# A change to a kernel

A Trainium2 kernel in Tile for eight cores. Each change is traced through the code before it is run; then its result is given, and at the end why.

## The inputs

From the reference program:

~~~python
D_MODEL = 1024
BATCH = 1
SEQ = 256
DEPTH = 2
GRID_W = 64
CTX_LEN = 256
LN_EPS = 1e-5
HEAD_DIM = 64
N_HEADS_A = D_MODEL // (2 * HEAD_DIM)
V_DIM = 2 * HEAD_DIM
QK_W = N_HEADS_A * 2 * HEAD_DIM
V_W = N_HEADS_A * V_DIM
ATTN_OUT = V_W
ATTN_SCALE = HEAD_DIM ** -0.5
Q_BLOCK = 128
ROPE_BASE = 10000.0
ROPE_AXIS_PAIRS = HEAD_DIM // 4
CHUNK = 128
SGU_GROUPS = 4
SGU_W = D_MODEL // 2
SGU_GC = SGU_W // SGU_GROUPS
AB_IN = 2 * QK_W + V_W + 2 * SGU_W
AB_OUT = ATTN_OUT + SGU_W
AB_SPLITS = [QK_W, 2 * QK_W, 2 * QK_W + V_W, 2 * QK_W + V_W + SGU_W]
POOL_WINDOWS = (2, 4, 8, 16)
N_POOL_GROUPS = len(POOL_WINDOWS)
POOL_W = D_MODEL
POOL_GC = POOL_W // N_POOL_GROUPS
P_HEADS = 8
N_KEYS = 128
N_EXPERTS = N_KEYS * N_KEYS
P_TOPK = 16
D_KEY = 256
D_KEY_HALF = D_KEY // 2
PEER_BLOCK = 128
kernel_name = 'hybrid_diffattn_sgu_pool_peer_trunk'
~~~

The reference program's inputs, by name, type and shape, before any split over the cores:

~~~text
x: bfloat16 [1, 256, 1024]
c: bfloat16 [1, 1024]
ctx: bfloat16 [1, 256, 1024]
c_ctx: bfloat16 [1024]
ada_w: bfloat16 [2, 1024, 6144]
ada_b: bfloat16 [2, 6144]
ln_g: bfloat16 [2, 2, 1024]
ln_b: bfloat16 [2, 2, 1024]
ab_w_in: bfloat16 [1, 1024, 4096]
ab_w_out: bfloat16 [1, 1536, 1024]
diff_lam: bfloat16 [1, 4, 64]
diff_norm_g: bfloat16 [1, 128]
sgu_ln_g: bfloat16 [1, 512]
sgu_ln_b: bfloat16 [1, 512]
sgu_w: bfloat16 [1, 4, 128, 128]
sgu_b: bfloat16 [1, 4, 128]
pool_w_in: bfloat16 [1, 1024, 1024]
pool_w_grp: bfloat16 [1, 4, 256, 256]
pool_scale: bfloat16 [1, 1024]
pool_w_out: bfloat16 [1, 1024, 1024]
peer_wq: bfloat16 [2, 1024, 2048]
peer_keys: bfloat16 [2, 8, 2, 128, 128]
peer_u: bfloat16 [2, 16384, 1024]
peer_v: bfloat16 [2, 16384, 1024]
~~~

## The kernel

This version passes the check below. Parts that the changes do not touch are left out, as marked.

~~~python
import contextlib
import math
import numpy as np
import ml_dtypes
import concourse.bass as bass
from concourse import mybir
import concourse.kernels.custom_comms.mesh as mesh
BF = mybir.dt.bfloat16
F32 = mybir.dt.float32
U16 = mybir.dt.uint16
ACT = mybir.ActivationFunctionType
ALU = mybir.AluOpType
AX = mybir.AxisListType
RG = [list(range(8))]
ALPHA = 4.0 ** 0.25
EPS = 1e-5
LAM_INIT = 0.8 - 0.6 * math.exp(0.0)
NEG = -3.0e38
LN_EXP = "natural_log_exp_and_others"
GELU = "gelu_apprx_tanh_and_others"
def input_shard_spec():
    s8 = ("core_a", "core_b", "hbm")
# ... lines 23 to 33 left out
def _consts():
    bf = ml_dtypes.bfloat16
    rows = np.repeat(np.arange(4, dtype=np.float32), 64)
    cols = np.tile(np.arange(64, dtype=np.float32), 4)
# ... lines 38 to 63 left out
    iota = np.tile(np.arange(128, dtype=np.float32), (128, 1))
    def raw(a):
        return np.ascontiguousarray(a).view(np.uint16)
# ... lines 67 to 72 left out
def kernel(tc, ins, outs):
# ... lines 74 to 77 left out
    V, T, S, G = nc.vector, nc.tensor, nc.scalar, nc.gpsimd
    with contextlib.ExitStack() as st:
        P = st.enter_context(tc.sbuf_pool(name="main", bufs=1))
        W2 = st.enter_context(tc.sbuf_pool(name="work", bufs=2))
        PU = st.enter_context(tc.psum_pool(name="psU", bufs=3))
        PV = st.enter_context(tc.psum_pool(name="psV", bufs=3))
        PT = st.enter_context(tc.psum_pool(name="psT", bufs=2))
        st.enter_context(tc.manual_schedule())
        cnt = [0]
        def nm(s):
            cnt[0] += 1
            return "%s_%d" % (s, cnt[0])
        def sb(shape, dt, name, tag=None):
            return P.tile(shape, dt, name=nm(name), tag=tag or name)
        def wk(shape, dt, tag):
            return W2.tile(shape, dt, name=nm(tag), tag=tag)
        def pu(shape, dt=F32):
            return PU.tile(shape, dt, name=nm("pu"), tag="U")
        def pv(shape, dt=F32):
            return PV.tile(shape, dt, name=nm("pv"), tag="V")
        def pt(shape, dt=BF):
            return PT.tile(shape, dt, name=nm("pt"), tag="T")
        def evac(o, i, k):
            if k % 2 == 0:
                V.tensor_copy(o, i)
            else:
                S.copy(o, i)
        hist = []
        SYNC = mybir.DependencyInfo(mybir.DependencyClass.Sync, mybir.DependencyReason.DATA)
        def ld(o, i, after=None, depth=0):
            d = nc.sync.dma_start(o, i).ins
            if after is not None:
                tc.add_manual_dep(d, after.name, SYNC, reason="paced load")
# ... lines 111 to 113 left out
            if depth:
                acc = n
                for (pd, pn) in reversed(hist):
                    acc += pn
                    if acc > (depth << 18):
                        tc.add_manual_dep(d, pd.name, SYNC, reason="paced load")
# ... lines 120 to 122 left out
        def bc(ap, n, ax):
            sh = list(ap.shape)
            sh.insert(ax, n)
            return ap.unsqueeze(ax).to_broadcast(sh)
# ... lines 127 to 146 left out
        def tcols(rows, n, name):
            p = pt([128, n])
            T.transpose(p[:], rows, ident[0:n, 0:n])
            c = sb([128, n], F32, name)
            V.tensor_copy(c[:], p[:])
            return c
# ... lines 153 to 156 left out
        def warm(n):
            p = pt([128, 512], F32)
            for _ in range(n):
                T.matmul(p[:], wz[:, 0:128], wz[:], start=True, stop=True)
# ... lines 161 to 167 left out
        def ada(Aw, n, bias, ns, name, ps=None):
            pm = (ps or pv)([128, n, ns], F32)
            e = None
            for m in range(n):
                for k in range(8):
                    mm = T.matmul(pm[:, m, :], Aw[:, k, m * 128:(m + 1) * 128], sil[:, k, 0:ns], start=(k == 0), stop=(k == 7))
                    e = e or mm.ins
            src = sb([128, n, ns], F32, name + "s")
            V.tensor_tensor(src[:], pm[:], bc(bias, ns, 2), ALU.add)
            M = sb([128, 8, n * ns], F32, name)
            mesh.tile_mesh_allgather_device(tc, M[:], src[:].rearrange("p m s -> p (m s)"), "R p m -> S p R m", replica_groups=RG)
            return M[:].rearrange("p r (m s) -> p (r m) s", s=ns), e
# ... lines 180 to 220 left out
        def load_q(l):
            keys[l] = sb([128, 2, 128], BF, "keys%d" % l)
            ld(keys[l][:], ins["peer_keys"][l, 0].rearrange("h k d -> k h d"), depth=5)
            wq[l] = sb([128, 8, 256], BF, "wq%d" % l, "wq")
            for h in range(2):
                ld(wq[l][:, h * 4:h * 4 + 4], ins["peer_wq"][l].rearrange("(k p) n -> p k n", p=128)[:, h * 4:h * 4 + 4], depth=5)
# ... lines 227 to 241 left out
        def load_v0(ev):
            for i in range(12, 16):
                ld(R3[:, i], uview[0, :, i], after=zi["z"] if i == 12 else None, depth=4)
            for i in range(16):
                ld(vS[0][:, i], vview[0, :, i], after=ev if i == 0 else None, depth=4)
            for h in range(4):
                ld(A1[:, h * 2:h * 2 + 2], adv[1, :, h * 2:h * 2 + 2, bass.ds(pid * 768, 768)], depth=3)
            ld(pmb[:], dr["pool"][bass.ds(pid * 48, 48), :], depth=3)
            for k in range(8):
                ld(Wi[:, k], ins["pool_w_in"][0, k * 128:k * 128 + 128], depth=4)
            for g in range(4):
                ld(Wg[:, g], ins["pool_w_grp"][0, g].rearrange("(c p) n -> p c n", p=128), depth=4)
        fill = []
        late = []
        def F(n, eng=None, big=True):
            for _ in range(min(n, len(fill))):
                fill.pop(0)(eng, big)
        def queue_u(l, raw):
            uT[l] = sb([128, 16, 8, 128], BF, "uT_%d" % l, "uT")
            def chunk(i, eng, big):
                p = (pu if big else pt)([128, 8, 128], BF)
                for k in range(8):
                    T.transpose(p[:, k, :], raw[:, i, k * 128:(k + 1) * 128], ident)
                if eng == "later":
                    late.append(lambda e: evac(uT[l][:, i, :, :], p[:], e))
                else:
                    evac(uT[l][:, i, :, :], p[:], i if eng is None else eng)
            fill.extend([(lambda eng, big, i=i: chunk(i, eng, big)) for i in range(16)])
# ... lines 270 to 342 left out
        def fold(gi, sc, sh, name):
            A = sb([128, 8], F32, name + "A")
            B = sb([128, 8], F32, name + "B")
            s1 = wk([128, 8], F32, "fs")
            G.tensor_scalar(s1[:], sc, 1.0, None, ALU.add)
            G.tensor_tensor(A[:], lng[:, gi * 8:gi * 8 + 8], s1[:], ALU.mult)
            G.tensor_tensor(B[:], lnb[:, gi * 8:gi * 8 + 8], s1[:], ALU.mult)
            G.tensor_tensor(B[:], B[:], sh, ALU.add)
            return A[:], B[:]
# ... lines 352 to 355 left out
        Z = sb([128, 2, 2], F32, "Z")
        mx = sb([128, 4], F32, "mx")
        rz = sb([128, 2, 2], F32, "rz")
        def score(b, m):
            pS = pu([128, 512])
            T.matmul(pS[:], qT[m * 64:m * 64 + 64, b * 128:b * 128 + 128], kT[m * 64:m * 64 + 64, :], start=True, stop=True)
            c = b * 2 + m
            V.tensor_reduce(mx[:, c:c + 1], pS[:], AX.X, ALU.max)
            V.tensor_scalar(mx[:, c:c + 1], mx[:, c:c + 1], -0.125, None, ALU.mult)
            S.activation(asc[:, c], pS[:], ACT.Exp, bias=mx[:, c:c + 1], scale=0.125, accum_out=Z[:, b, m:m + 1])
# ... lines 366 to 373 left out
        def tr(b, m, eng):
            c = b * 2 + m
            pT = pt([128, 4, 128]) if b == 0 else pu([128, 4, 128], BF)
            for jj in range(4):
                T.transpose(pT[:, jj, :], asc[:, c, jj * 128:(jj + 1) * 128], ident)
            aT = asc[:, 4 + c].rearrange("p (j n) -> p j n", j=4)
            if eng == 0:
                V.tensor_copy(aT, pT[:])
            else:
                S.copy(aT, pT[:])
        def pv_mm(b, m):
            c = b * 2 + m
            if m == 0:
                po[b] = pv([128, 2, 128])
            aT = asc[:, 4 + c].rearrange("p (j n) -> p j n", j=4)
            for jj in range(4):
                T.matmul(po[b][:, m, :], aT[:, jj, :], vv[:, jj, :], start=(jj == 0), stop=(jj == 3))
        def combine(b):
            V.reciprocal(rz[:, b], Z[:, b])
            V.tensor_tensor(rz[:, b, 1:2], rz[:, b, 1:2], lam[:], ALU.mult)
            V.tensor_scalar(o32[:, b, 1], po[b][:, 1, :], rz[:, b, 1:2], None, ALU.mult)
            V.scalar_tensor_tensor(o32[:, b, 0], po[b][:, 0, :], rz[:, b, 0:1], o32[:, b, 1], ALU.mult, ALU.subtract)
            S.activation(sqj[:], o32[:, b, 0], ACT.Square, accum_out=ssq[:, b:b + 1])
            S.activation(rst[:, b:b + 1], ssq[:, b:b + 1], ACT.Ln, bias=epst[:], scale=1.0 / 128)
            S.activation(rst[:, b:b + 1], rst[:, b:b + 1], ACT.Exp, scale=-0.5)
        ao = sb([128, 2, 128], BF, "ao")
        def att_out(b):
            V.tensor_scalar(ao[:, b], o32[:, b, 0], rst[:, b:b + 1], None, ALU.mult)
            pT = pt([128, 4, 2, 16])
            T.transpose(pT[:].rearrange("p s b t -> p (s b t)"), ao[:, b], ident)
            V.tensor_scalar(aoT[:].rearrange("p b s t -> p s b t")[:, b * 4:b * 4 + 4], pT[:], ng8[:, 0:1], None, ALU.mult)
# ... lines 405 to 472 left out
        def window(b, lo, n):
            v = pf[:, b]
            return bass.AP(v.tensor, v.offset + lo * 8, [list(v.ap[0]), [128, 8], [1, n * 8]])
        def exchange(i, b, stream, n):
            yr = sb([128, 8, 256], BF, "yr", "H")[:].rearrange("p r f -> p (r f)")
            o = yr[:, 0:n * 64].rearrange("p (r f) -> p r f", r=8)
            mesh.tile_mesh_alltoall_device(tc, o, i, replica_groups=RG, stream=stream)
            cur[b] = o
        def rscatter(o, i, stream):
            mesh.tile_mesh_einops_device(tc, o, i, reduce="R p S f -> S p f", op=ALU.add, replica_groups=RG, stream=stream)
# ... lines 483 to 527 left out
        def bcv(ap, n):
            return ap.unsqueeze(1).to_broadcast([128, n, 8])
        def psum8(n, res):
            py = pv([128, n, 8], F32)
            o = py[:].rearrange("p t k -> p (t k)")
            T.matmul(o, aI[:], res.rearrange("p t k -> p (t k)"), start=True, stop=False)
            def rest(part):
                for rr in range(8):
                    T.matmul(o, ident, part[:, rr, :], start=False, stop=(rr == 7))
                return py[:]
            return rest
        def zsum(res, y, lo, hi):
            z = zz[:, 0, lo:hi]
            V.scalar_tensor_tensor(z, res, ALPHA, y, ALU.mult, ALU.add)
            return z
        def flush(*eng):
            for e in eng:
                if late:
                    late.pop(0)(e)
# ... lines 547 to 568 left out
        def gather(name):
            H = sb([128, 8, 8, 32], BF, name, "H")
            mesh.tile_mesh_allgather_device(tc, H[:].rearrange("p r k t -> p r (k t)"), ho[:].rearrange("p k t -> p (k t)"), "R p f -> S p R f", replica_groups=RG, stream=2)
            return [H[:, :, :, 0:16], H[:, :, :, 16:32]]
        def residual(g, b, x, cut):
            def wide(v):
                return v.unsqueeze(1).unsqueeze(1).to_broadcast([128, 2, 16, 8])
            w = flat32(xg)
            G.tensor_tensor(w, cut(zc), wide(g), ALU.mult)
            G.tensor_tensor(w, w, cut(rsd).unsqueeze(3).to_broadcast([128, 2, 16, 8]), ALU.mult)
            G.tensor_tensor(x, w, wide(b), ALU.add)
        def flat32(x):
            return x[:, 0:32].rearrange("p (c t) k -> p c t k" if len(x.shape) == 3 else "p (c t) -> p c t", c=2)
        def own48(x):
            return x[:].rearrange("p (c t) k -> p c t k" if len(x.shape) == 3 else "p (c t) -> p c t", c=3)[:, 0:3:2]
        keysT = [None, None]
        def prep_keys(l):
            p = pt([128, 2, 128])
            for h in range(2):
                T.transpose(p[:, h, :], keys[l][:, h, :], ident)
            keysT[l] = sb([128, 2, 128], BF, "keysT%d" % l)
            V.tensor_copy(keysT[l][:], p[:])
# ... lines 591 to 602 left out
        RECT = ((0, 2, 16, 0), (2, 8, 5, 32), (8, 16, 1, 62))
        def scores(l, H):
            pq = pv([128, 2, 128])
            for h in range(2):
                for k in range(8):
                    T.matmul(pq[:, h, :].rearrange("p (r t) -> p r t", r=8), wq[l][:, k, h * 128:h * 128 + 128], H[:, :, k, :], start=(k == 0), stop=(k == 7))
            q = wk([128, 2, 128], BF, "q")
            S.copy(q[:], pq[:])
            F(1, 1)
            s = pv([128, 2, 128])
            for h in range(2):
                T.matmul(s[:, h, :], q[:, h, :], keysT[l][:, h, :], start=True, stop=True)
            return s
        def topk_a(s):
# ... lines 617 to 625 left out
            X = wk([128, 70], F32, "X")
# ... lines 627 to 635 left out
        def topk_b(part):
# ... lines 637 to 655 left out
            Y = wk([128, 70], F32, "Y")
# ... lines 657 to 669 left out
            PK = wk([128, 3, 16], BF, "PK")
# ... lines 671 to 675 left out
        def send_picks(PK, b):
            pk = pt([48, 128])
            T.transpose(pk[:], PK[:].rearrange("p x k -> p (x k)"), ident)
            ss = wk([48, 128], BF, "ss")
            S.copy(ss[:], pk[:])
            sd = wk([128, 3, 16], BF, "sd")
            mesh.tile_mesh_alltoall_device(tc, sd[:], ss[:], "R (x k) (S t) -> S (R k) x t", sizes={"k": 16}, replica_groups=RG, stream=b)
            return sd
        def onehots(sd, b, st):
            if b == 0:
                st["oh"] = sb([128, 16, 1024], BF, "oh", "R3")
            ohv = st["oh"][:].rearrange("p (a c) d -> p a (c d)", c=2)
            Bo = ohv[:, 2 * b].rearrange("p (j t) -> p j t", t=16)
            Ao = ohv[:, 2 * b + 1].rearrange("p (j t) -> p j t", t=16)
            sh = [128, 128, 16]
            V.tensor_tensor(Bo, iotaE[:], sd[:, 1, :].unsqueeze(1).to_broadcast(sh), ALU.is_equal)
            V.tensor_tensor(Ao, iotaE[:], sd[:, 0, :].unsqueeze(1).to_broadcast(sh), ALU.is_equal)
            V.tensor_tensor(Ao, Ao, sd[:, 2, :].unsqueeze(1).to_broadcast(sh), ALU.mult)
            return Ao, Bo
        def gates(Ao, Bo, b, steps):
            GT = sb([128, 128, 16], BF, "GT%d" % b, "wo_" if b else "GT")
            for t4 in range(4):
                next(steps, None)
                pG = pv([128, 4, 128])
                for tt in range(4):
                    T.matmul(pG[:, tt, :], Bo[:, :, t4 * 4 + tt], Ao[:, :, t4 * 4 + tt], start=True, stop=True)
                S.copy(GT[:, :, t4 * 4:t4 * 4 + 4].rearrange("p i t -> p t i"), pG[:])
            Gd = wk([128, 8, 256], BF, "Gd")
            mesh.tile_mesh_alltoall_device(tc, Gd[:], GT[:].rearrange("p (S i) t -> p S (i t)", S=8), replica_groups=RG, stream=b)
            return Gd
        def weigh(act, Gd, b):
            for i4 in range(4):
                a = act[:, b, i4 * 4:i4 * 4 + 4, :].rearrange("p i (r t) -> p i r t", r=8)
                g = Gd[:].rearrange("p r (i t) -> p i r t", i=16)[:, i4 * 4:i4 * 4 + 4]
                w = V.tensor_tensor(a, a, g, ALU.mult).ins
            return w
        def peer(l, H, res, gate, mid, pre_v, norm0, win):
            act = sb([128, 2, 16, 128], BF, "actp", "act")
            st = {}
            pend = []
            def usteps(c):
                b, i4 = divmod(c, 4)
                p = pu([128, 4, 128])
                for ii in range(4):
                    for k in range(8):
                        T.matmul(p[:, ii, :].rearrange("p (r t) -> p r t", r=8), uT[l][:, i4 * 4 + ii, k, :], H[b][:, :, k, :], start=(k == 0), stop=(k == 7))
                    yield
                pend.append((p, b, i4))
            def umm(c):
                for _ in usteps(c):
                    pass
            def ugelu(n):
                for _ in range(n):
                    p, b, i4 = pend.pop(0)
                    S.activation(act[:, b, i4 * 4:i4 * 4 + 4, :], p[:], ACT.Gelu_apprx_tanh)
            s0 = scores(l, H[0])
            s1 = scores(l, H[1])
            A0 = topk_a(s0)
            F(1, 1)
            umm(0)
            A1 = topk_a(s1)
            F(16, 1)
            S.preload_act_table_set(GELU)
            ugelu(1)
            umm(1)
            ugelu(1)
            PK0 = topk_b(A0)
            umm(2)
            ugelu(1)
            sd0 = send_picks(PK0, 0)
            PK1 = topk_b(A1)
            umm(3)
            ugelu(1)
            sd1 = send_picks(PK1, 1)
            umm(4)
            ugelu(1)
            umm(5)
            ugelu(1)
            Ao, Bo = onehots(sd0, 0, st)
            steps = usteps(6)
            Gd0 = gates(Ao, Bo, 0, steps)
            for _ in steps:
                pass
            ugelu(1)
            Ao, Bo = onehots(sd1, 1, st)
            steps = usteps(7)
            Gd1 = gates(Ao, Bo, 1, steps)
            for _ in steps:
                pass
            ugelu(1)
            S.preload_act_table_set(LN_EXP)
            w0 = weigh(act, Gd0, 0)
            mid(w0)
            weigh(act, Gd1, 1)
            pre_v()
            out_half([((lambda d, i=i: vS[l][:, i, d * 128:d * 128 + 128]), act[:, 0, i, :]) for i in range(16)], gate, 0, lambda: None, win)
            def hook():
                n = win[0][1]
                norm0(res[:, 0:n], rs[:, 0:n * 8].rearrange("p (t k) -> p t k", k=8), n)
            if l:
                return act, hook
            out_half([((lambda d, i=i: vS[l][:, i, d * 128:d * 128 + 128]), act[:, 1, i, :]) for i in range(16)], gate, 1, hook, win)
        def mix_norm(z, f, nf, first, second):
            first()
            ev = norm(z, 0, 32, f[0], f[1], ho[:].rearrange("p k t -> p t k"), second)
            H = gather("H")
            flush(1, 0, 1)
            nf(ev)
            return H
        st2 = {}
        HE = sb([128, 10, 128], BF, "HE")
        he = sb([128, 128], BF, "he")
        def fill0(ev):
            residual(lng[:, 0:8], lnb[:, 0:8], own48(res48), flat32)
            G.tensor_copy(he[:].rearrange("p (c t k) -> p c t k", c=2, k=8), res48[:].rearrange("p (c t) k -> p c t k", c=6)[:, 0:6:5])
            G.memset(HE[:, 0], 0.0)
            G.memset(HE[:, 9], 0.0)
            G.memset(pf[:, 0, 136:144], 0.0)
            G.memset(pf[:, 1, 0:8], 0.0)
            mesh.tile_mesh_allgather_device(tc, HE[:, 1:9], he[:], "R p f -> S p R f", replica_groups=RG, stream=2)
            G.tensor_copy(res48[:, 16:24].rearrange("p t k -> p (t k)"), HE[:, bass.ds(pidg + 2, 1), 0:64].rearrange("p o f -> p (o f)"))
            G.tensor_copy(res48[:, 24:32].rearrange("p t k -> p (t k)"), HE[:, bass.ds(pidg, 1), 64:128].rearrange("p o f -> p (o f)"))
            load_v0(ev)
            F(6)
        H = mix_norm(more(cur[None]), f0, fill0, lambda: F(1, "later"), lambda: F(2, "later"))
        def mod1():
            M1_, _ = ada(A1, 6, bA[:, 6:12], 1, "M1", pt)
            M1 = st2["M1"] = M1_[:, :, 0]
            st2["f1"] = fold(1, M1[:, 8:16], M1[:, 0:8], "f1")
            st2["f2"] = fold(2, M1[:, 32:40], M1[:, 24:32], "f2")
        def load_u1(w0):
            u1 = sb([128, 16, 1024], BF, "u1", "R3")
            queue_u(1, u1)
            for i in range(12):
                ld(u1[:, i], uview[1, :, i], after=w0 if i == 0 else None, depth=3)
            Wo = st2["Wo"] = sb([128, 16, 1024], BF, "Wo", "R2")
            for k in range(8):
                ld(Wo[:, k], ins["pool_w_out"][0, k * 128:k * 128 + 128], depth=4)
            for i in range(12, 16):
                ld(u1[:, i], uview[1, :, i], depth=4)
            load_q(1)
            ld(Wo[:, 8, 0:128], dr["bd"][:], depth=4)
        def load_v1(lo, hi, after):
            if lo == 0:
                vS[1] = sb([128, 16, 1024], BF, "vS1", "R4")
            for i in range(lo, hi):
                ld(vS[1][:, i], vview[1, :, i], after=after if i == lo else None, depth=4)
        hp = sb([128, 8, 48], BF, "hp")
        def centre(z, b):
            lo, hi = b * 24, b * 24 + 24
            V.tensor_reduce(s2[:, 0, lo:hi], z, AX.X, ALU.add)
            S.activation(zz[:, 1, lo:hi], z, ACT.Square)
            if b:
                F(1, "later")
            pm = pt([128, 24], F32)
            T.matmul(pm[:], ones[:], s2[:, 0, lo:hi], start=True, stop=True)
            if b:
                F(2, "later")
            V.tensor_copy(msb[:, lo:hi], pm[:])
            V.tensor_tensor(zc[:, lo:hi], z, bc(msb[:, lo:hi], 8, 2), ALU.subtract)
            V.tensor_tensor(hp[:, :, lo:hi].rearrange("p k t -> p t k"), zc[:, lo:hi], bcv(st2["f1"][0], 24), ALU.mult)
            V.tensor_reduce(s2[:, 1, lo:hi], zz[:, 1, lo:hi], AX.X, ALU.add)
        def rstd_v(pm, n, np):
            m2 = wk([128, 48], F32, "m2")[0:np, 0:n]
            V.tensor_copy(msb[0:np, 0:n], pm[:, 0])
            V.tensor_tensor(m2, msb[0:np, 0:n], msb[0:np, 0:n], ALU.mult)
            V.tensor_tensor(m2, pm[:, 1], m2, ALU.subtract)
            return m2
        def rstd_s(o, m2, np):
            S.activation(o, m2, ACT.Ln, bias=epst[0:np])
            S.activation(o, o, ACT.Exp, scale=-0.5)
        hp = sb([128, 8, 48], BF, "hp")
        def win_mm(b, cj, p):
            for c in cj:
                for k in range(8):
                    T.matmul(p[:, c, b * 24:b * 24 + 24], Wi[:, k, c * 128:c * 128 + 128], hp[:, k, b * 24:b * 24 + 24], start=(k == 0), stop=(k == 7))
        peer(0, H, res48, M0b[:, 24:32], load_u1, mod1, lambda x, y, n: centre(zsum(x, y, 0, 24), 0), [(8, 24), (0, 24)])
        M1 = st2["M1"]
        f1, f2 = st2["f1"], st2["f2"]
        Wo = st2["Wo"]
        tail = Wo[:].rearrange("p a d -> p (a d)")[:, 8192:16384]
        bdb = tail[:, 0:128]
        BD = tail[:, 128:384].bitcast(F32)
        LG = tail[:, 384:640].bitcast(F32)
        LB = tail[:, 640:896].bitcast(F32)
        rep2 = tail[:, 896:1152].rearrange("p (s t k) -> p s t k", s=2, t=16)
        GB = tail[:, 1152:3200].bitcast(F32)
        pft = tail[:, 5248:6272]
        yl = tail[:, 6272:7296].rearrange("p (r f) -> p r f", r=8)
        zL = tail[:, 7296:7552].bitcast(F32)
        ob = tail[:, 7552:7680]
        sq = tail[:, 7680:7936].bitcast(F32)
        glo = tail[:, 7936:7952].bitcast(F32)
        g2 = M1[:, 40:48]
        ghl = tail[:, 7952:7968].rearrange("p (w k) -> p w k", w=2)
        G.tensor_copy(ghl[:, 0], g2)
        G.tensor_tensor(glo, g2, ghl[:, 0], ALU.subtract)
        G.tensor_copy(ghl[:, 1], glo)
        def gate_rows(h):
            p = pu([128, 4, 128], F32)
            for k in range(4):
                for w in range(2):
                    T.matmul(p[:, k], ghl[:, w, h * 4 + k:h * 4 + k + 1].to_broadcast([128, 128]), ident, start=(w == 0), stop=(w == 1))
            late.append(lambda e: evac(GB[:, h * 512:h * 512 + 512], p[:].rearrange("p k f -> p (k f)"), e))
        ms = sb([128, 2, 16, 128], BF, "ms", "act")[:].rearrange("p b i t -> p (b i t)")
        zT = ms[:, 0:384].rearrange("p (c n) -> p c n", c=8)
        pz = pv([128, 8, 48])
        win_mm(0, range(8), pz)
        V.tensor_copy(zT[:, :, 0:24], pz[:, :, 0:24])
        more = psum8(24, res48[:, 24:48])
        F(1, 0)
        centre(more(cur[1]), 1)
        flush(1)
        win_mm(1, range(4), pz)
        pc = pt([48, 2], F32)
        for q in range(2):
            T.matmul(pc[:, q:q + 1], s2[:, q, :], ones[:, 0:1], start=True, stop=True)
        pm = pt([128, 2, 48], F32)
        T.matmul(pm[:], ones[:], s2[:], start=True, stop=True)
        win_mm(1, range(4, 8), pz)
        flush(1)
        rc = sb([48, 1], F32, "rc")
        rstd_s(rc[:], rstd_v(pc[:].rearrange("p (q o) -> p q o", o=1), 1, 48), 48)
        vr = rstd_v(pm[:], 48, 128)
        V.tensor_copy(zT[:, 0:4, 24:48], pz[:, 0:4, 24:48])
        S.copy(zT[:, 4:8, 24:48], pz[:, 4:8, 24:48])
        rstd_s(rsd[:], vr, 128)
        zs = sb([48, 1024], BF, "zs", "xo32")[:].rearrange("p (g n) -> p g n", g=4)
        pg = [pv([48, 2, 256]), pv([48, 2, 256])]
        for g in range(4):
            for c in range(2):
                ev = T.matmul(pg[g // 2][:, g % 2], zT[:, 2 * g + c, :], Wg[:, g, c, :], start=(c == 0), stop=(c == 1)).ins
        F(1, "later")
        for g in range(4):
            if g % 2:
                S.activation(zs[:, g], pg[g // 2][:, g % 2], ACT.Identity, scale=rc[:, 0:1])
            else:
                V.tensor_scalar(zs[:, g], pg[g // 2][:, g % 2], rc[:, 0:1], None, ALU.mult)
        flush(1)
        x2a = sb([128, 8, 32], F32, "x2a")
        gb = sb([128, 2, 8], F32, "gb")
        G.tensor_scalar(gb[:, 0], lng[:, 8:16], ALPHA, None, ALU.mult)
        G.tensor_scalar(gb[:, 1], lnb[:, 8:16], ALPHA, None, ALU.mult)
        residual(gb[:, 0], gb[:, 1], x2a[:].rearrange("p k (c t) -> p c t k", c=2), own48)
        pmo = [pv([128, 4, 32]), pv([128, 4, 32])]
        m2 = ms[:, 384:640].rearrange("p (c n) -> p c n", c=8)
        for g in range(4):
            for c in range(2):
                T.matmul(pmo[g // 2][:, (g % 2) * 2 + c], zs[:, g, c * 128:c * 128 + 128], pmb[:, g * 32:g * 32 + 32], start=True, stop=True)
        F(1, "later")
        for h in range(2):
            V.tensor_tensor(m2[:, h * 4:h * 4 + 4], pmo[h][:], bc(psc[:, h * 4:h * 4 + 4], 32, 2), ALU.mult)
        def km(x):
            return x.rearrange("p n k -> p (n k)")[:, 0:256].rearrange("p (k n) -> p k n", k=8)
        zk, qk2, zck = km(zz[:, 0]), km(zz[:, 1]), km(zc[:])
        for j in range(4):
            py = pv([128, 2, 32])
            for dd in range(2):
                d = j * 2 + dd
                for e in range(8):
                    T.matmul(py[:, dd], Wo[:, e, d * 128:d * 128 + 128], m2[:, e], start=(e == 0), stop=(e == 7))
            for dd in range(2):
                d = j * 2 + dd
                V.scalar_tensor_tensor(zk[:, d], py[:, dd], M1[:, 16 + d:17 + d], x2a[:, d], ALU.mult, ALU.add)
            S.activation(qk2[:, j * 2:j * 2 + 2], zk[:, j * 2:j * 2 + 2], ACT.Square)
        pst = []
        for q, v in enumerate((zk, qk2)):
            V.tensor_reduce(s2[:, q, 0:32], v.rearrange("p k n -> p n k"), AX.X, ALU.add)
            pst.append(pt([128, 32], F32))
            T.matmul(pst[q][:], ones[:], s2[:, q, 0:32], start=True, stop=True)
        gate_rows(0)
        gate_rows(1)
        mv0, mv1 = msb[:, 0:32], wk([128, 48], F32, "m2")[:, 0:32]
        V.tensor_copy(mv0, pst[0][:])
        S.activation(mv1, pst[0][:], ACT.Square)
        V.tensor_tensor(mv1, pst[1][:], mv1, ALU.subtract)
        S.activation(rsd[:, 0:32], mv1, ACT.Ln, bias=epst[:])
        S.activation(rsd[:, 0:32], rsd[:, 0:32], ACT.Exp, scale=-0.5)
        V.tensor_tensor(zck, zk, bc(mv0, 8, 1), ALU.subtract)
        zAk = km(zA[:])
        V.tensor_tensor(zAk, zck, bc(f2[0], 32, 2), ALU.mult)
        V.tensor_tensor(zAk, zAk, bc(rsd[:, 0:32], 8, 1), ALU.mult)
        ev = V.tensor_tensor(ho[:], zAk, bc(f2[1], 32, 2), ALU.add).ins
        H = gather("H")
        flush(1, 0, 1, 0)
        load_v1(0, 16, ev)
        x3 = sb([128, 32, 8], F32, "x3", "xr")
        xk = km(xg[:])
        G.tensor_tensor(xk, zck, bc(lng[:, 16:24], 32, 2), ALU.mult)
        G.tensor_tensor(xk, xk, bc(rsd[:, 0:32], 8, 1), ALU.mult)
        G.tensor_tensor(x3[:].rearrange("p n k -> p k n"), xk, bc(lnb[:, 16:24], 32, 2), ALU.add)
        G.tensor_copy(BD, bdb)
        for s, c in enumerate((lng, lnb)):
            G.tensor_copy(rep2[:, s], c[:, 24:32].unsqueeze(1).to_broadcast([128, 16, 8]))
        prep_keys(1)
        F(5)
        def nothing(*a):
            pass
        of = sb([128, 8, 2, 16], BF, "of")
        def rows():
            p = pt([128, 2, 128], F32)
            for s in range(2):
                T.matmul(p[:, s], rep2[:, s].rearrange("p t k -> p (t k)"), ident, start=True, stop=True)
            S.copy(LG, p[:, 0])
            S.copy(LB, p[:, 1])
        of = sb([128, 8, 16], BF, "of")
        act, hook = peer(1, H, x3, M1[:, 40:48], nothing, rows,
                         lambda x, y, n: norm(zsum(x, y, 0, n), 0, n, lng[:, 24:32], lnb[:, 24:32], of[:].rearrange("p k t -> p t k")), [(8, 16), (8, 16)])
        for q in range(4):
            p = pv([128, 256])
            for i in range(16):
                T.matmul(p[:], act[:, 1, i, :], vS[1][:, i, q * 256:q * 256 + 256], start=(i == 0), stop=(i == 15))
            if q == 2:
                hook()
            V.tensor_tensor(pft[:, q * 256:q * 256 + 256], p[:], GB[:, q * 256:q * 256 + 256], ALU.mult)
        yr = yl
        mesh.tile_mesh_alltoall_device(tc, yr, pft, "R (S t) (k f) -> S (t k) R f", sizes={"t": 16, "k": 8}, replica_groups=RG, stream=1)
        pz = pv([128, 128])
        T.matmul(pz[:], x3[:, 16:32].rearrange("p t k -> p (t k)"), aI[:], start=True, stop=False)
        oview = out[0].rearrange("(R b p) f -> b p R f", b=2, p=16)
        OA = sb([16, 2, 8, 1024], BF, "OA", "R3")
        oc = sb([48, 1024], BF, "oc", "xo32")[0:16, :].rearrange("p (k f) -> p k f", k=8)
        for hh in range(2):
            p = pt([16, 4, 128])
            for k4 in range(4):
                T.transpose(p[:, k4, :], of[:, hh * 4 + k4], ident)
            S.copy(oc[:, hh * 4:hh * 4 + 4, :], p[:])
        mesh.tile_mesh_allgather_device(tc, OA[:, 0], oc.rearrange("p k f -> p (k f)"), "R p f -> S p R f", replica_groups=RG, stream=2)
        nc.sync.dma_start(out=oview[0], in_=OA[:, 0])
        for rr in range(8):
            T.matmul(pz[:], ident, yr[:, rr, :], start=False, stop=(rr == 7))
        st1 = sb([128, 2], F32, "st1")
        S.activation(sq, pz[:], ACT.Square, accum_out=st1[:, 1:2])
        V.tensor_reduce(st1[:, 0:1], pz[:], AX.X, ALU.add)
        pm = pt([128, 2], F32)
        T.matmul(pm[:], BD, st1[:], start=True, stop=True)
        mn = sb([128, 2], F32, "mn")
        rl = sb([128, 1], F32, "rl")
        V.tensor_copy(mn[:], pm[:])
        V.tensor_tensor(rl[:], mn[:, 0:1], mn[:, 0:1], ALU.mult)
        V.tensor_tensor(rl[:], mn[:, 1:2], rl[:], ALU.subtract)
        S.activation(rl[:], rl[:], ACT.Ln, bias=epst[:])
        S.activation(rl[:], rl[:], ACT.Exp, scale=-0.5)
        V.scalar_tensor_tensor(zL, pz[:], mn[:, 0:1], LG, ALU.subtract, ALU.mult)
        V.scalar_tensor_tensor(ob, zL, rl[:, 0:1], LB, ALU.mult, ALU.add)
        mesh.tile_mesh_allgather_device(tc, OA[:, 1], ob, "R (t k) f -> S t R (k f)", sizes={"k": 8}, replica_groups=RG, stream=2)
        nc.sync.dma_start(out=oview[1], in_=OA[:, 1])
~~~

## The check

Each version is built for the chip and then run in the instruction-level simulator with its race detector on. The run must end, and the outputs must be finite and agree with the reference within bounds. A version can fail by a data race, a semaphore race, a deadlock, NaN or inf, wrong values, a read of memory that it has not written, or a refusal by the build. The simulator fills memory that was never written with NaN and refuses most reads of bytes that still belong to an earlier tile. Tile gives a tile its slot at its first write; tiles of one tag take their slots in the order in which the code first writes them, while other ready work may be reordered; a deadlock over slots is found when the kernel is built. The race detector takes semaphore waits and drains, with what follows from them, as order. Queue order serves between TensorE's matmuls and transposes, except in the row-tile case below; on another engine it does not order a compute instruction's write after an earlier compute instruction's read, whatever the distance. It also counts as data races, when nothing orders them, two engines on one PSUM bank and 32-partition quadrant, reads included; two matmuls from different row tiles of one tiling mode into one bank and quadrant; and two Pool instructions in which different Q7 cores both read or both write the same 16 partitions, the cores being counted from each operand's start partition. A wait on an engine's compute instruction covers its earlier compute instructions. Most reads of SBUF or PSUM bytes last written under another tensor's name are refused, padding included.

## Change 1, to the kernel above

~~~diff
--- before.py
+++ after.py
@@ -922,7 +922,6 @@
         for g in range(4):
             for c in range(2):
                 T.matmul(pmo[g // 2][:, (g % 2) * 2 + c], zs[:, g, c * 128:c * 128 + 128], pmb[:, g * 32:g * 32 + 32], start=True, stop=True)
-        F(1, "later")
         for h in range(2):
             V.tensor_tensor(m2[:, h * 4:h * 4 + 4], pmo[h][:], bc(psc[:, h * 4:h * 4 + 4], 32, 2), ALU.mult)
         def km(x):
@@ -938,12 +937,13 @@
                 d = j * 2 + dd
                 V.scalar_tensor_tensor(zk[:, d], py[:, dd], M1[:, 16 + d:17 + d], x2a[:, d], ALU.mult, ALU.add)
             S.activation(qk2[:, j * 2:j * 2 + 2], zk[:, j * 2:j * 2 + 2], ACT.Square)
+        F(1, "later")
+        gate_rows(0)
         pst = []
         for q, v in enumerate((zk, qk2)):
             V.tensor_reduce(s2[:, q, 0:32], v.rearrange("p k n -> p n k"), AX.X, ALU.add)
             pst.append(pt([128, 32], F32))
             T.matmul(pst[q][:], ones[:], s2[:, q, 0:32], start=True, stop=True)
-        gate_rows(0)
         gate_rows(1)
         mv0, mv1 = msb[:, 0:32], wk([128, 48], F32, "m2")[:, 0:32]
         V.tensor_copy(mv0, pst[0][:])
@@ -957,7 +957,7 @@
         V.tensor_tensor(zAk, zAk, bc(rsd[:, 0:32], 8, 1), ALU.mult)
         ev = V.tensor_tensor(ho[:], zAk, bc(f2[1], 32, 2), ALU.add).ins
         H = gather("H")
-        flush(1, 0, 1, 0)
+        flush(1, 0, 1)
         load_v1(0, 16, ev)
         x3 = sb([128, 32, 8], F32, "x3", "xr")
         xk = km(xg[:])
@@ -968,7 +968,7 @@
         for s, c in enumerate((lng, lnb)):
             G.tensor_copy(rep2[:, s], c[:, 24:32].unsqueeze(1).to_broadcast([128, 16, 8]))
         prep_keys(1)
-        F(5)
+        F(3)
         def nothing(*a):
             pass
         of = sb([128, 8, 2, 16], BF, "of")
~~~

### Trace

1. Hunks in order.
   - Hunk 1 drops `F(1, "later")` after the `pmo` matmuls (one u1 chunk, one PSUM tile of tag U, one entry in `late`).
   - Hunk 2 puts that call after the `j` loop, and moves `gate_rows(0)` ahead of the `pst` matmuls (tag U, one `late` entry; `pst` uses tag T).
   - Hunk 3 changes `flush(1, 0, 1, 0)` to `flush(1, 0, 1)`: three pops of `late` instead of four.
   - Hunk 4 changes `F(5)` to `F(3)`: two fewer chunks of `fill` there.

2. Hunk 1 and the moved `F`: is anything read before its chunk is made? `chunk` writes only a fresh `pu` tile, and its evacuation into `uT[1]` is deferred. `uT[1]` is first read by `umm(0)` in `peer(1, ...)`, after the flush. The `m2` products read only `pmo` and `psc`. The move alone takes nothing from them.

3. Tag U slots (3 bufs), counted from `centre(more(cur[1]), 1)`. Just before it, `F(1, 0)` evacuates at once. `centre` with b=1 runs `F(1, "later")` and `F(2, "later")`, so `late` is 3. `flush(1)` gives 2, the second `flush(1)` gives 1. `F(1, "later")` after `pg` gives 2, and the `flush(1)` after `zs` gives 1. In the new order, `F(1, "later")` gives 2, `gate_rows(0)` gives 3, and `gate_rows(1)` gives 4. This assumes `late` is empty at the start and `fill` is not drained; the visible consumption is 1+3+1+1 = 6 of 16 chunks. The old four-argument flush agrees with exactly four entries.

4. Does `gate_rows(1)` deadlock as the fourth U tile on three slots? Its matmuls wait for the oldest entry, popped first by `flush(1, ...)` as `S.copy` (odd argument). Ahead of it on ScalarE are the `mv1` Square and the Ln and Exp; these need `pst`, whose matmuls precede `gate_rows(1)` on TensorE. VectorE's work up to `ev` likewise needs `pst` and no `gate_rows(1)` result. So the slot frees and no cycle forms. `gate_rows(0)` is the third tile and fits beside the two pending chunks without waiting, so `pst` is not blocked behind it.

5. Do the operands of `gate_rows(0)` exist at its new place? It reads `ghl` and `ident`. `ghl` is written by `G.tensor_copy(ghl[:, 0], g2)` and `G.tensor_copy(ghl[:, 1], glo)` far earlier. The matmuls write a fresh U tile. That move is sound.

6. Hunk 3: which entries remain? The order of `late` is the chunk after `pg`, the moved chunk, gate half 0, gate half 1. The earlier flushes popped the three from `centre`. `flush(1, 0, 1)` pops the first two chunks and gate half 0. What is left is `evac(GB[:, h * 512:h * 512 + 512], ...)` with h=1.

7. Is the leftover popped later? After that `flush`, the printed calls are `load_v1`, `residual`-like Pool code, `prep_keys(1)`, `F(3)`, `rows`, `peer(1, ...)`, the `q` loop and the tail. `F(3)` passes `eng=None`, so it evacuates its own tile directly and pops only `fill`. `scores`, `usteps`, `ugelu`, `send_picks`, `onehots`, `gates` and `weigh` hold no `flush`; `mix_norm`, which does, is not called again. `topk_a` and `topk_b` are partly left out, `out_half` and `norm` wholly; no printed line shows a pop in them. On the printed lines, the `evac` for h=1 is never issued.

8. Who else writes `GB[:, 512:1024]`? `GB = tail[:, 1152:3200].bitcast(F32)`, and `tail` starts at element 8192 of `Wo`, that is row 8. Columns 512 to 1023 of `GB` are tail elements 2176 to 3199. The loads into `Wo` cover rows 0 to 7 and `Wo[:, 8, 0:128]`, tail elements 0 to 127. `LG`, `LB`, `rep2` end at 1152, and `pft` begins at 5248. No printed writer covers 2176 to 3199.

9. The reader: in the loop over `q`, `V.tensor_tensor(pft[:, q * 256:q * 256 + 256], p[:], GB[:, q * 256:q * 256 + 256], ALU.mult)`. With q=0 and q=1 it reads columns 0 to 511, written by half 0. With q=2 it reads 512 to 767, unwritten under `Wo`; the R2 slot holds bytes of an earlier tile or none at all. q=3 repeats it for 768 to 1023.

10. Hunk 4: are all 16 chunks made? Six, then `F(3)` makes 9, two `scores` calls make 11, `F(1, 1)` 12, and `F(16, 1)` takes the last 4. `umm(0)` needs chunks 0 to 3; `umm(1)` onward runs after `F(16, 1)`. That closes. Each of the last four needs a U slot beside the one pending `umm(0)` tile, and each is evacuated at once, so they rotate.

11. Forecast: slots, ordering of `pst`, and chunk counts hold. The missing fourth pop strands the second half of the gate rows, and the read at q=2 meets memory no one wrote under `Wo`. This holds on every schedule; the only doubt is a pop in unprinted lines. The run should be stopped at that read.

Verdict before the run: it reads memory that it has not written, or goes out of bounds (chance of passing: 5 in 100).

### Result

The version read memory that it had not written, or went out of bounds.

~~~text
concourse.bass_interp.WorkerFailure: Worker process crashed during simulation: 1 (exit code 1), 2 (exit code 1), 3 (exit code 1), 4 (exit code 1), 5 (exit code 1), 6 (exit code 1), 7 (exit code 1), 8 (exit code 1)
Worker 1 raised RuntimeError: Attempt to read data for sbuf tensor Wo_213_1459 (id: 134) accessed memory that's potentially conflicting with
- vS0_26_229 (line 91, id: 28)
(The other workers' errors are in this exception's `raised`, and on stderr.)
~~~

## Trying a fix

Steps 6, 7 and 9 found it: with three pops the `GB` half for h=1 is never written. Worker 1's refused read of `Wo_213_1459` is the q=2 read of columns 512 to 767, where bytes of `vS0_26_229` remain. `flush` must pop all four entries.

~~~diff
--- before.py
+++ after.py
@@ -958,5 +958,5 @@
         ev = V.tensor_tensor(ho[:], zAk, bc(f2[1], 32, 2), ALU.add).ins
         H = gather("H")
-        flush(1, 0, 1)
+        flush(1, 0, 1, 0)
         load_v1(0, 16, ev)
         x3 = sb([128, 32, 8], F32, "x3", "xr")
~~~

Four pops match the four entries, so both halves of `GB` are written before any product reads them. The fourth copy goes to VectorE after `ev`. `gate_rows(1)` still waits only for the first popped copy, whose ScalarE predecessors need `pst`, already issued. `F(3)` leaves four chunks for `F(16, 1)`, each copied at once beside one pending `umm(0)` tile. The small risk is a fault in left-out lines that the early stop hid. Chance of passing: 94 in 100.

The patched version passed the check.

The run confirms that four pops suffice with the other hunks kept, on the simulator only, since the patched version was not run on a chip. The patch cures the fault by issuing the missing copy. It gives up the whole of hunk 3, so the passing version is the change with hunks 1, 2 and 4 alone. The cause gives "the q=2 read" as fact, but the message names no instruction, so that reading is likely, drawn from the code.

## Why change 1 failed

The deciding rule is one of the check's: most reads of SBUF or PSUM bytes last written under another tensor's name are refused. Before the change, the fourth pop in `flush(1, 0, 1, 0)` protected the reads of `GB` at q=2 and q=3. A chip would be harmed too, by the code: the copy is never issued, so stale bits would be used as fp32 gates for columns 512 to 1023 of `pft` (not run).

The trace in hindsight. Steps 6 and 7 decided it, and they hold: three pops against four queued entries, the leftover being the h=1 `evac`.

Step 3 assumed `late` empty at the start, and step 7 rested on no pop in left-out lines; the failure, and the pass of the patched version with one more pop, agree with both. Step 9 left open "bytes of an earlier tile or none at all": the message settles on an earlier tile.

To carry over. When a change alters where deferred evacuations are queued or how many are popped, recount the queue at every push and pop, and check that the last entry is issued before its destination is first read.
